# A change to a kernel

A Trainium2 kernel in raw Bass. Each change is traced through the code before it is run; then its result is given, and at the end why.

## The inputs

From the reference program:

~~~python
D_MODEL = 1024
BATCH = 1
SEQ = 256
DEPTH = 2
DEC_BATCH = 8
DEC_SEQ = 16
PAST_LEN = 512
CHUNK = 64
Q_BLOCK = 128
HEAD_DIM = 64
H_SB = 6
H_FOX = 6
H_DSA = 6
MIX_W = 6 * 64
IDX_HEADS = 4
IDX_DIM = 64
TOPK_MAX = 256
N_BRANCH = 3
D_FF = 2816
ROPE_THETA = 10000.0
EPS = 1e-6
FFN_RES = 0.5
N_MOD = 9
N_NORM = 6
SPLIT_SIZES = (3 * MIX_W, 3 * MIX_W, H_FOX, 3 * MIX_W, IDX_HEADS * IDX_DIM, IDX_DIM, IDX_HEADS, N_BRANCH * D_MODEL)
N_IN = 9 * MIX_W + H_FOX + IDX_HEADS * IDX_DIM + IDX_DIM + IDX_HEADS + N_BRANCH * D_MODEL
kernel_name = 'hybrid_streaming_sb_fox_dsa_step'
_drawn_inputs = setup_inputs
def setup_inputs(seed: int = 0) -> dict:
    key = jax.random.key(seed)
    ks = jax.random.split(key, 21)
    def nrm(k, shape):
        return jax.random.normal(k, shape, dtype=jnp.float32)
    kv_sb = (DEPTH, DEC_BATCH, PAST_LEN, H_SB, HEAD_DIM)
    kv_fox = (DEPTH, DEC_BATCH, PAST_LEN, H_FOX, HEAD_DIM)
    kv_dsa = (DEPTH, DEC_BATCH, PAST_LEN, H_DSA, HEAD_DIM)
    return {
        'x_prompt': nrm(ks[0], (BATCH, SEQ, D_MODEL)),
        'x_sample': nrm(ks[1], (DEC_BATCH, DEC_SEQ, D_MODEL)),
        'cache_sb_k': nrm(ks[2], kv_sb),
        'cache_sb_v': nrm(ks[3], kv_sb),
        'cache_fox_k': nrm(ks[4], kv_fox),
        'cache_fox_v': nrm(ks[5], kv_fox),
        'cache_fox_logf': jax.nn.log_sigmoid(1.0 + 0.5 * nrm(ks[6], (DEPTH, DEC_BATCH, PAST_LEN, H_FOX))),
        'cache_dsa_k': nrm(ks[7], kv_dsa),
        'cache_dsa_v': nrm(ks[8], kv_dsa),
        'cache_dsa_kidx': nrm(ks[9], (DEPTH, DEC_BATCH, PAST_LEN, IDX_DIM)),
        'c_prompt': nrm(ks[10], (BATCH, D_MODEL)),
        'c_sample': nrm(ks[11], (DEC_BATCH, D_MODEL)),
        'norm_g': 1.0 + 0.05 * nrm(ks[12], (DEPTH, N_NORM, D_MODEL)),
        'w_ada': nrm(ks[13], (DEPTH, D_MODEL, N_MOD * D_MODEL)) * (0.5 * D_MODEL ** -0.5),
        'b_ada': 0.02 * nrm(ks[14], (DEPTH, N_MOD * D_MODEL)),
        'ffn_w_in': nrm(ks[15], (DEPTH, 2, D_MODEL, 2 * D_FF)) * D_MODEL ** -0.5,
        'ffn_w_out': nrm(ks[16], (DEPTH, 2, D_FF, D_MODEL)) * D_FF ** -0.5,
        'w_in': nrm(ks[17], (DEPTH, D_MODEL, N_IN)) * D_MODEL ** -0.5,
        'b_forget': 1.0 + 0.1 * nrm(ks[18], (DEPTH, H_FOX)),
        'w_branch': nrm(ks[19], (DEPTH, N_BRANCH, MIX_W, D_MODEL)) * MIX_W ** -0.5,
        'w_out': nrm(ks[20], (DEPTH, D_MODEL, D_MODEL)) * D_MODEL ** -0.5,
    }
def setup_inputs(seed=0):
    import zlib
    import numpy as np
    out = dict(_drawn_inputs(seed))
    spreads = {}
    factors = {}
    for name, (base, spread) in spreads.items():
        noise = np.random.default_rng([zlib.crc32(name.encode()), seed]).standard_normal(out[name].shape)
        drawn = base * np.exp(spread * noise) if base else spread * noise
        out[name] = __import__('jax').numpy.asarray(drawn.astype(out[name].dtype))
    for name, factor in factors.items():
        out[name] = (out[name] * factor).astype(out[name].dtype)
    return out
~~~

## The kernel

This version passes the check below. Parts that the changes do not touch are left out, as marked.

~~~python
import concourse.bass as bass
from concourse import mybir
from contextlib import ExitStack, contextmanager
ALU = mybir.AluOpType
ACT = mybir.ActivationFunctionType
AXX = mybir.AxisListType.X
F32 = mybir.dt.float32
P = 128
D = 1024
KD = D // P
NPROMPT = 256
NB = 8
# ... lines 13 to 16 left out
DEPTH = 2
# ... lines 18 to 20 left out
NH = 6
HD = 64
NPAIR = NH // 2
MIX = NH * HD
NBR = 3
SB, FOX, DSA = range(NBR)
IH = 4
FF = 2816
NFF = FF // P
NC = 9
NMOD = 9
# ... lines 32 to 50 left out
N_ADA, N_ADA_FIRST = 18, 4
PAIRS = NFF
PLAIN = 3
SEVENS = PAIRS - PLAIN
# ... lines 55 to 62 stand in the diff
R_GATE = R_PROJ + N_PROJ
R_BRANCH = R_GATE + N_GATE - 1
# ... lines 65 to 75 left out
def program(nc, t):
    with ExitStack() as ctx:
# ... lines 78 to 81 left out
        X = sb("X", KD * T)[:, :].rearrange("p (k t) -> p k t", k=KD)
# ... lines 83 to 85 left out
        QR = sb("QR", 12960)
# ... lines 87 to 94 left out
        MOD = [sb(f"MOD{l}", NMOD * KD * NC)[:, :].rearrange("p (m c) -> p m c", c=NC) for l in range(DEPTH)]
        BG = [sb(f"BG{l}", 120) for l in range(DEPTH)]
        MASKS = sb("MASKS", 3 * 2 * NPROMPT)[:, :].rearrange("p (r q k) -> p r q k", r=3, q=2)
# ... lines 98 to 102 left out
        ZERO = sb("ZERO", KEYS)
# ... lines 104 to 108 left out
        AR = sb("AR", P)
        DMB = sb("DMB", 2 * NPROMPT)[:, :].rearrange("p (q k) -> p q k", q=2)
        ST = sb("ST", 64)
# ... lines 112 to 114 left out
        def big(off, n):
            return BIG[:, off:off + n]
# ... lines 117 to 119 left out
        G = big(0, 24 * T).rearrange("p (j t) -> p j t", t=T)
# ... lines 121 to 132 left out
        TO = [QKTR[:, 0:KF * HALF], QBLKR[:, 0:KF * HALF], QKTR[:, KF * HALF:2 * KF * HALF], HR[:, 0:KF * HALF]]
        TO = [x.rearrange("p (k t) -> p k t", t=HALF) for x in TO]
# ... lines 135 to 140 stand in the diff
        XIN = QKTR[:, 0:KD * 512].rearrange("p (k w) -> p k w", w=512)
        XGATE = QKTR[:, 0:KD * MIX].rearrange("p (k w) -> p k w", w=MIX)
# ... lines 143 to 149 left out
        RL, ISC = qr(QX, 1024), qr(QX + 1024, NPROMPT)
# ... lines 151 to 166 left out
        EP, LP = (qr(i * 1536, 1536).rearrange("p (h k) -> p h k", h=NH) for i in (1, 2))
        ZP = [[qr(o, 768).rearrange("p (h k) -> p h k", h=NPAIR) for o in zs] for zs in ((0, 768), (6144, QX + 1536))]
        PTP = qr(3 * 1536, 1536).rearrange("p (h k q) -> p h k q", h=NH, k=2)
        GB = qr(QX, 1536).rearrange("p (h k) -> p h k", h=NH)
# ... lines 171 to 178 left out
        BX = (BX0, BX1)
# ... lines 180 to 185 left out
        def ring(l, r, k, w):
            s = (l * RINGS + r) % 2
            return RING[:, s * 4096:s * 4096 + k * w].rearrange("p (k w) -> p k w", w=w)
        PS = ctx.enter_context(nc.psum_tensor("PS", [P, 8, 512], F32))
# ... lines 190 to 200 left out
        first_full = [sem(f"first_full{i}") for i in range(N_ADA_FIRST)]
        bg_full, bg_ready, bg_free = sem("bg_full"), sem("bg_ready"), sem("bg_free")
        acc_ready, ar_ready, ada_full = sem("acc_ready"), sem("ar_ready"), sem("ada_full")
        mod_ready, mod_free, coef_ready = sem("mod_ready"), sem("mod_free"), sem("coef_ready")
# ... lines 205 to 210 left out
        po_ready, p1o_copied, po_taken, ysum_ready = sem("prodo_ready"), sem("p1o_copied"), sem("prodo_taken"), sem("ysum_ready")
        gu_ready, eg_ready, gu_free, half_used = sem("gu_ready"), sem("eg_ready"), sem("gu_free"), sem("half_used")
        y_ready, y_free = sems("y_ready"), sems("y_free")
        p_ready, p_free = sem("p_ready"), sem("p_free")
# ... lines 215 to 247 left out
        def chained(eng, chain):
            n = [0]
            def begin():
                settle(eng)
                eng.sem_clear(chain)
                n[0] = 0
            def link(ins):
                n[0] += 1
                ins.then_inc(chain, 1)
                eng.wait_ge(chain, n[0])
# ... lines 258 to 261 left out
        def _(sp):
# ... lines 263 to 266 left out
            sp.dma_start(BIG[1:NC, 0:D], t["c_sample"]).then_inc(in_c, 16)
# ... lines 268 to 271 left out
            def ada_weights(dst, a, full):
                w = t["w_ada"][a // N_ADA].rearrange("(k p) n -> p k n", p=P)
                for k in range(0, KD, 4):
                    sp.dma_start(dst[:, k:k + 4, :], w[:, k:k + 4, bass.ds(a % N_ADA * 512, 512)]).then_inc(full, 16)
# ... lines 276 to 288 left out
            def load_in(l, f, i):
                r = R_IN[f] + i - 1
                load(l, r, ffn_in(l, f, ring(l, r, KD, 512), i))
            def load_out(l, f, mp, half):
                r = R_OUT[f] + 2 * mp + half
                w = t["ffn_w_out"][l, f].rearrange("(k p) n -> p k n", p=P)
                if mp < SEVEN_OUT:
                    j, n = SLAB[half]
                    d = ring(l, r, 2 * n, 256)
                    rows = [(d[:, i * n:(i + 1) * n, :], w[:, i * KF + j:i * KF + j + n]) for i in range(2)]
                else:
                    d = ring(l, r, KF, 256)
                    rows = [(d[:, a:b, :], w[:, half * KF + a:half * KF + b]) for a, b in ((0, 6), (6, KF))]
                load(l, r, [(x, y[:, :, bass.ds(mp * 256, 256)]) for x, y in rows])
            def by_k(l, r, w, col, width, k=KD):
                d = ring(l, r, k, width)
# ... lines 305 to 319 stand in the diff
                        i = (n - 1) // 2
                        sp.wait_ge(gu_ready, gu + n + 1)
                        if 1 <= i <= 8:
# ... lines 323 to 329 stand in the diff
                    mp, half = divmod(blk, 2)
                    if half == 0:
                        sp.wait_ge(half_used, l * 8 + f * 4 + mp + 1)
# ... lines 333 to 340 stand in the diff
                        sp.dma_start(XGATE[:, k:k + 4, :], w[:, k:k + 4, COL_GATE:COL_GATE + MIX]).then_inc(xslot_full, 16)
                elif l + 1 < DEPTH:
                    load_first_in(l + 1, 0)
            def first_two_in(l, f):
                b = 3 * l + 2 * f - 1
                if b < 0:
                    sp.wait_ge(acc_ready, 1)
                elif f == 0:
                    sp.wait_ge(half_used, l * 8)
                else:
                    sp.wait_ge(y_ready[1], b * KD + 4)
                load_in(l, f, 1)
                if b < 0:
                    sp.wait_ge(acc_ready, 2)
                else:
                    sp.wait_ge(y_ready[1], b * KD + KD)
# ... lines 357 to 364 left out
            for l in range(DEPTH):
# ... lines 366 to 368 left out
                for i in range(N_PROJ):
# ... lines 370 to 372 left out
                    elif i == 1:
                        sp.wait_ge(y_ready[1], 3 * l * KD + KD)
                    elif i == 2:
                        sp.wait_ge(p_ready, l * 30 + 4)
                    elif i == 3:
# ... lines 378 to 383 left out
                    else:
# ... lines 385 to 390 stand in the diff
                                         t["cache_fox_logf"][l][:, c * P:c * P + P, :].rearrange("b p h -> p b h")).then_inc(gc_full, 16)
# ... lines 392 to 405 left out
                def gates(g):
                    r = R_GATE + g - 1
                    if g <= 2:
                        sp.wait_ge(p_ready, l * 30 + 24 + 3 * g)
# ... lines 410 to 415 stand in the diff
                sp.wait_ge(is_done, l + 1)
# ... lines 417 to 475 left out
        def _(pe):
            def full(l, r):
                n = l * RINGS + r
                pe.wait_ge(slot_full[n % 2], 32 * (n // 2 + 1))
# ... lines 480 to 503 left out
            def ada_unit(w, bank=6, col=0):
                for k in range(KD):
                    for j in range(4):
                        mm = pe.matmul(PS[32 * j:32 * j + 32, bank, col:col + P], CT[:, k, :], w[:, k, j * P:(j + 1) * P],
                                       start=(k == 0), stop=(k == KD - 1))
                mm.then_inc(acc_ready, 1)
            def ada_turned(a):
# ... lines 511 to 524 stand in the diff
                        return XIN, p
                    return ring(l, R_IN[f] + p // 2 - 1, KD, 512), p % 2
# ... lines 527 to 529 left out
                for p in range(3):
# ... lines 531 to 533 left out
                    if p == 2:
                        full(l, R_IN[f])
# ... lines 536 to 559 left out
                for p in range(PLAIN, PAIRS):
# ... lines 561 to 569 left out
                    bank = 3 * ((p + 1) % 2)
                    def product(bank, g, a, x):
                        for k in range(4):
                            mm = pe.matmul(PS[:, bank, GROUP[g]], a[:, k, :], x[:, k, :], start=(k == 0), stop=(k == 3))
                        return mm
                    product(bank, 0, gate[:, lo], H[:, lo, GROUP[0]])
                    product(bank, 1, gate[:, hi], H[:, hi, GROUP[0]]).then_inc(prod_ready, 1)
# ... lines 577 to 580 left out
                    if pending is not None:
                        pe.wait_ge(ar_ready, pending + 1)
                    product(6, 1, sw[:, 1], TH[:, 1]).then_inc(prod_ready, 1)
                    product(bank + 1, 0, sw[:, 0], TH[:, 0])
                    product(bank + 1, 1, up[:, lo], TH[:, 2]).then_inc(prod_ready, 1)
                    product(bank + 2, 0, sw[:, 2], H[:, hi, GROUP[1]])
                    product(bank + 2, 1, up[:, hi], TH[:, 3]).then_inc(gu_ready, 1)
# ... lines 588 to 602 stand in the diff
                for mp in range(SEVEN_OUT):
                    n = fn * SEVEN_OUT + mp
                    for half in range(2):
                        r = R_OUT[f] + 2 * mp + half
                        j, kn = SLAB[half]
                        full(l, r)
                        w = ring(l, r, 2 * kn, 256)
                        a11, a12, a21, a22 = (w[:, i * kn:(i + 1) * kn, m * P:(m + 1) * P] for m in range(2) for i in range(2))
                        s1, s2, s4 = (x[:, 0:kn * P].rearrange("p (k c) -> p k c", c=P) for x in SO[half])
                        t1, t2, t3, t4 = (x[:, j:j + kn, :] for x in TO)
                        b11, b21, b22 = HID[:, j:j + kn, GROUP[0]], HID[:, KF + j:KF + j + kn, GROUP[0]], HID[:, KF + j:KF + j + kn, GROUP[1]]
                        first = half == 0
                        def product(bank, a, x):
                            for k in range(kn):
                                mm = pe.matmul(PS[:, bank, 0:HALF], a[:, k, :], x[:, k, :],
                                               start=(half == 0 and k == 0), stop=(half == 1 and k == kn - 1))
# ... lines 619 to 627 left out
                        if first and mp:
                            pe.wait_ge(po_taken, 3 * n - 2)
# ... lines 630 to 638 stand in the diff
                            pe.wait_ge(po_taken, 3 * n - 1)
                        product(5, s1, t1)
# ... lines 641 to 643 left out
                        if not first:
                            mm.then_inc(y_ready[0], 2)
# ... lines 646 to 650 left out
                        if first and mp:
                            pe.wait_ge(po_taken, 3 * n)
                        product(1, s4, b22).then_inc(so_free, 1)
# ... lines 654 to 678 stand in the diff
                        for k in range(k2):
                            mm = pe.matmul(PS[:, m + 2, 0:HALF], w[:, k, m * P:(m + 1) * P], HID[:, half * k2 + k, GROUP[1]],
                                           start=(half == 0 and k == 0), stop=(half == 1 and k == k2 - 1))
                            if half == 0 and m == 0 and k == 4:
                                sums(2 * b + 1, 0)
                            if half == 0 and m == 0 and k == 9:
                                mean(2 * b + 1, 0)
                            if half == 1 and m == 0 and k == 9 and b < 5:
                                sums(2 * b + 2, 0)
                            if half == 1 and m == 1 and k == 4 and b < 5:
                                mean(2 * b + 2, 0)
                        if half == 1:
# ... lines 691 to 698 stand in the diff
            pe.wait_ge(bg_full, 64)
            for i in range(DEPTH):
# ... lines 701 to 704 left out
            for a in range(N_ADA_FIRST):
                pe.wait_ge(first_full[a], 32)
                ada_unit(ADA_FIRST[a])
                ada_turned(a)
            pe.wait_ge(bg_free, 2)
            for l in range(DEPTH):
# ... lines 711 to 726 left out
                bank = (4, 5, 3)
                pe.wait_ge(xslot_full, 32 * (3 * l + 2))
                for n in GATE_FIRST:
                    if n == 2:
                        pe.wait_ge(y_free[1], 8 * b + 10)
                    for k in range(KD):
                        if n == 0:
                            pe.wait_ge(h_ready[0], 8 * (b + 1) + k + 1)
                        pe.matmul(PS[:, bank[n], 0:HALF], XGATE[:, k, n * P:(n + 1) * P], H[:, k, GROUP[0]],
# ... lines 736 to 744 left out
                for n in GATE_FIRST:
                    for k in range(KD):
                        if n == 0:
                            pe.wait_ge(h_ready[1], 8 * (b + 1) + k + 1)
# ... lines 749 to 756 stand in the diff
                        pe.wait_ge(logf_ready, l + 1)
# ... lines 758 to 760 left out
                        for tt in range(2):
# ... lines 762 to 767 stand in the diff
                        full(l, r)
                    if taken:
                        pe.wait_ge(gate_taken, l * 24 + taken)
                    w = ring(l, r, KD, MIX)
                    for k in range(KD):
                        mm = pe.matmul(PS[:, bank, 0:T], w[:, k, (n % 3) * P:(n % 3 + 1) * P], H[:, k, :],
# ... lines 774 to 949 left out
                for m in range(KD):
# ... lines 951 to 960 left out
                    mm.then_inc(y_ready[0], 1)
                for m in range(KD):
# ... lines 963 to 976 left out
                    mm.then_inc(y_ready[1], 1)
# ... lines 978 to 996 left out
        def _(act):
            begin, link = chained(act, ach)
            A = nc.scalar.activation
            act.wait_ge(in_c, 32)
            A(BIG[0:NC, D:2 * D], BIG[0:NC, 0:D], ACT.Sigmoid).then_inc(c_act, 1)
            for g in range(6):
                act.wait_ge(xt_ready, g + 1)
                ins = A(X[:, 4 * (g % 2):4 * (g % 2) + 4, (g // 2) * P:(g // 2 + 1) * P],
                        PS[:, g % 2, :].rearrange("p (k t) -> p k t", k=4), ACT.Copy)
                ins.then_inc(xt_free, 1)
# ... lines 1007 to 1012 left out
            def rstd(q, g):
                begin()
                act.wait_ge(ms_ready[g], q + 1)
                link(A(VAR[:, GROUP[g]], PS[:, 6 + g, 0:HALF], ACT.Ln, scale=1.0 / D, bias=EPSC[:, :]))
# ... lines 1017 to 1023 stand in the diff
                    A(h, h, ACT.Identity, scale=MOD[l][:, (3 * i + 1) * KD + k, 0:1],
                      bias=MOD[l][:, 3 * i * KD + k, 0:1]).then_inc(h_ready[g], 1)
            def take_y(b, m, g):
                l, i = divmod(b, 3)
                src = PS[:, (m % 2, 2 + (m % 4 if i == 1 else m % 2))[g], 0:HALF]
                gain = MOD[l][:, (3 * i + 2) * KD + m, 0:1]
                act.wait_ge(y_ready[g], 8 * b + m + 1)
                A(SQ[:, m, GROUP[g]], src, ACT.Square).then_inc(sq_ready[g], 1)
                if g == 0:
                    A(Y[:, m, 0:HALF], src, ACT.Identity, scale=gain).then_inc(y_free[0], 1)
                else:
                    A(Y[:, m, HALF:NPROMPT], src[:, 0:NPROMPT - HALF], ACT.Identity, scale=gain)
                    A(Y[:, m, NPROMPT:T], src[:, NPROMPT - HALF:HALF], ACT.Copy).then_inc(y_free[1], 1)
            def scaled_y(b, m):
# ... lines 1038 to 1041 left out
                for g in range(2):
                    act.wait_ge(sq_ready[g], 8 * (2 * b + 1) + m + 1)
                    y = Y[:, m, PROMPT_PART[g]]
                    A(y, y, ACT.Identity, scale=gain).then_inc(y_free[g], 1)
            def swiglu_in(l, f):
# ... lines 1047 to 1055 left out
                for p in range(PLAIN, PAIRS):
                    act.wait_ge(gu_free, gu + p + 2)
                    act.wait_ge(prod_ready, 3 * ((2 * l + f) * SEVENS + p - PLAIN) + 1)
                    A(P1C[:, p % 2, :], PS[:, 3 * ((p + 1) % 2), 0:HALF], ACT.Copy).then_inc(p1_copied, 1)
                    opened(p)
# ... lines 1061 to 1067 stand in the diff
                    if n:
                        act.wait_ge(po_taken, 3 * n - 1)
                    A(P1O, PS[:, 3, 0:HALF], ACT.Copy).then_inc(p1o_copied, 1)
# ... lines 1071 to 1095 left out
            for l in range(DEPTH):
# ... lines 1097 to 1099 left out
                def projected(n):
# ... lines 1101 to 1103 left out
                    if kind < 9:
                        dst = VT[:, kind // 3, tt, :] if kind % 3 == 2 else QK[:, kind // 3, tt, (kind % 3) * MIX:(kind % 3 + 1) * MIX]
                        A(dst, PS[:, n % 3, 0:MIX], ACT.Copy).then_inc(p_free, 1)
                    else:
# ... lines 1108 to 1113 stand in the diff
                def store(name, r, src):
                    cols = slice(0, MIX) if src is VT else slice(MIX, 2 * MIX)
# ... lines 1116 to 1121 left out
                rstd(2 * b + 2, 1)
                modulate_prompt(b + 1, 1, range(KD))
# ... lines 1124 to 1131 stand in the diff
                        link(A(LF[:, 1, :, :], LF[:, 0, :, :], ACT.Abs))
                        link(A(LF[:, 1, :, :], LF[:, 1, :, :], ACT.Exp, scale=-1.0))
                        A(LF[:, 2, :, :], LF[:, 1, :, :], ACT.Ln, bias=1.0).then_inc(logf_exp, 1)
# ... lines 1135 to 1144 left out
                    if n == 22:
# ... lines 1146 to 1148 left out
                        A(VAR[0:NH, 0:NPROMPT], PS[0:NH, 6, 0:NPROMPT], ACT.Copy).then_inc(gt_copied, 1)
# ... lines 1150 to 1160 left out
                for r in range(NBR):
                    for tt in range(TT):
                        for i in range(2):
                            act.wait_ge(qk_ready, l * 18 + (n + 1))
                            src = PS[:, 3 + n % 2, 0:MIX].rearrange("p (a t) -> p a t", a=NPAIR)
                            if tt < 2:
                                A(QKT[:, r, i, :, tt * P:(tt + 1) * P], src, ACT.Copy).then_inc(qk_free, 1)
                            elif i:
                                A(KNT[r], src, ACT.Copy).then_inc(qk_free, 1)
                            else:
# ... lines 1171 to 1173 left out
                                A(QBLK[64:128, r, :, :, NT:2 * NT], src[64:128], ACT.Copy).then_inc(qk_free, 1)
# ... lines 1175 to 1177 left out
                for tt in range(2):
# ... lines 1179 to 1181 left out
                    A(KITP[:, tt * P:(tt + 1) * P], PS[:, 5 + tt, 2 * P:3 * P], ACT.Copy).then_inc(it_free, 1)
# ... lines 1183 to 1185 left out
                for par in range(2):
                    s = slice(64 * par, 64 * par + 64)
                    for h in range(IH):
                        dst = QIP[s, h, :, NT * par:NT * par + NT]
                        src = PS[s, 5, h * P:(h + 1) * P].rearrange("p (i z t) -> p i z t", z=2, t=NT)[:, :, par, :]
                        ins = A(dst, src, ACT.Copy)
                        if par == 0 or h < IH - 1:
                            link(ins)
                ins.then_inc(it_free, 1)
# ... lines 1195 to 1198 left out
                A(KIT[64:128, :, PAST:KEYS], src[64:128, :, 1, :], ACT.Copy).then_inc(it_free, 1)
                take_gate(GATE_INDEX[2], 2)
                for bp in range(4):
                    act.wait_ge(it_ready, l * 8 + (5 + bp))
                    A(KIT[:, bp, 0:PAST], PS[:, 5 + bp % 2, :], ACT.Copy).then_inc(it_free, 1)
# ... lines 1204 to 1214 left out
                def exponentials(it):
# ... lines 1216 to 1220 left out
                    if r == SB:
                        for i in range(2):
                            link(A(LP[:, i * NPAIR:(i + 1) * NPAIR, :], z[i], ACT.Sigmoid, scale=-1.0))
                        for i in range(2):
                            ins = A(EP[:, i * NPAIR:(i + 1) * NPAIR, :], z[i], ACT.Sigmoid)
                            if i == 0:
                                link(ins)
                    else:
                        for h in range(NH):
                            ins = A(EP[:, h, :], z[h // NPAIR][:, h % NPAIR, :], ACT.Exp, bias=ST[:, p + h:p + h + 1],
# ... lines 1231 to 1233 left out
                    ins.then_inc(e_ready, 1)
# ... lines 1235 to 1238 left out
                for it in range(6):
                    r = it // 2
                    for g in range(3):
                        act.wait_ge(pt_ready, l * 18 + (3 * it + g + 1))
                        A(PTP[:, 2 * g:2 * g + 2, :, :], PS[:, 5 + (3 * it + g) % 2, :].rearrange("p (h k q) -> p h k q", h=2, k=2),
                          ACT.Copy).then_inc(pt_copied, 1)
# ... lines 1245 to 1247 left out
                    A(OT[:, 3 * r:3 * r + 3, (it % 2) * P:(it % 2 + 1) * P],
                      PS[:, 7, 0:MIX].rearrange("p (a q) -> p a q", a=NPAIR), ACT.Copy).then_inc(po_copied, 1)
# ... lines 1250 to 1252 left out
                def turned_keys(s):
# ... lines 1254 to 1257 left out
                    A(KT[s % 2][:, :, PAST:KEYS], KNT[r][:, :, b * NT:(b + 1) * NT], ACT.Copy).then_inc(kt_free, 1)
# ... lines 1259 to 1274 left out
                begin()
# ... lines 1276 to 1280 left out
                for m in range(KD):
                    g = G[:, m::KD, :]
# ... lines 1283 to 1289 stand in the diff
                take_y(b, 0, 1)
# ... lines 1291 to 1307 left out
            def taken_out(tt):
                for g in range(2):
                    n = 2 * tt + g
                    act.wait_ge(xt_ready, 6 + n + 1)
                    A(YOUT[:, tt * D + g * 512:tt * D + g * 512 + 512], PS[:, g, :], ACT.Copy).then_inc(xt_free, 1)
# ... lines 1313 to 1337 left out
        def _(dve):
            begin, link = chained(dve, vch)
# ... lines 1340 to 1389 left out
            def post_norm(b, g):
# ... lines 1391 to 1395 left out
                begin()
                for k in range(KD + 1):
# ... lines 1398 to 1400 left out
                    if k:
                        dve.wait_ge(vch, k)
# ... lines 1403 to 1411 stand in the diff
                V.tensor_tensor(MOD[l][:, m * 4:m * 4 + 4, :], PS[:, 7, 0:P].rearrange("p (m c) -> p m c", c=32)[:, :, 0:NC],
                                BG[l][:, m * 4:m * 4 + 4][..., None].to_broadcast([P, 4, NC]), ALU.add).then_inc(mod_free, 1)
            def coefficients(l, parts, a):
                begin()
                dve.wait_ge(mod_free, a + 2)
                for i, z in parts:
                    m = (3 * i + 1 + z) * KD
                    gain = BG[l][:, 72 + (2 * i + z) * KD:72 + (2 * i + z + 1) * KD][..., None].to_broadcast([P, KD, NC])
                    mod = MOD[l][:, m:m + KD, :]
                    if z == 0:
                        link(V.scalar_tensor_tensor(out=mod, in0=mod, scalar=1.0, in1=gain, op0=ALU.add, op1=ALU.mult))
                    else:
                        link(V.scalar_tensor_tensor(out=mod, in0=mod, scalar=(1.0 if i == 1 else 0.5), in1=gain,
                                                    op0=ALU.mult, op1=ALU.mult))
# ... lines 1426 to 1432 stand in the diff
                    for g in range(2):
                        dve.wait_ge(h_ready[g], 8 * (b + 1) + KD)
                    begin()
# ... lines 1436 to 1442 left out
                def weight_sums(p):
                    n = l * RINGS + R_IN[f] + p // 2 - 1
                    dve.wait_ge(slot_full[n % 2], 32 * (n // 2 + 1))
                    w, jj, sw = ring(l, R_IN[f] + p // 2 - 1, KD, 512), p % 2, SW[:, p % 2]
# ... lines 1447 to 1457 left out
                for p in range(PAIRS):
# ... lines 1459 to 1485 left out
                        V.tensor_tensor(HID[:, p, :], out[:, T:2 * T], FT[:, p % 2, :], ALU.mult).then_inc(gu_free, 1)
# ... lines 1487 to 1493 stand in the diff
                    if p + 2 < PAIRS and p >= 2:
# ... lines 1495 to 1502 stand in the diff
                begin()
# ... lines 1504 to 1508 left out
                ins = V.tensor_tensor(t2, b22, t1, ALU.subtract)
                if j + n == SLAB[1][0]:
                    ins.then_inc(to_ready, 1)
                else:
                    ins.then_inc(vch, 1)
                    dve.wait_ge(vch, 3)
            def out_weight_sums(l, f, q):
# ... lines 1516 to 1521 left out
                w = ring(l, R_OUT[f] + q, 2 * kn, 256)
                a11, a12, a21, a22 = (w[:, i * kn:(i + 1) * kn, m * P:(m + 1) * P] for m in range(2) for i in range(2))
                s1, s2, s4 = (x[:, 0:kn * P].rearrange("p (k c) -> p k c", c=P) for x in SO[q % 2])
                begin()
# ... lines 1526 to 1528 left out
                V.tensor_tensor(s2, s1, a11, ALU.subtract).then_inc(vch, 1)
                dve.wait_ge(vch, 3)
# ... lines 1531 to 1538 stand in the diff
                    V.tensor_tensor(TO[3][:, j:j + n, :], HID[:, KF + j:KF + j + n, GROUP[0]], TO[1][:, j:j + n, :],
# ... lines 1540 to 1555 stand in the diff
                    out = qr(2 * mp * T, 2 * T)
                    begin()
                    dve.wait_ge(p1o_copied, n + 1)
                    dve.wait_ge(po_ready, 3 * n + 2)
                    V.tensor_tensor(out[:, 0:HALF], PS[:, 4, 0:HALF], P1O, ALU.add).then_inc(po_taken, 1)
# ... lines 1561 to 1566 left out
                    V.tensor_tensor(out[:, 3 * HALF:4 * HALF], PS[:, 5, 0:HALF], U43O[:, GROUP[1]], ALU.add).then_inc(po_taken, 1)
                    dve.wait_ge(y_ready[1], 8 * b + 2 * mp + 2)
                    V.tensor_tensor(out[:, HALF:3 * HALF].rearrange("p (g t) -> p g t", g=2), PS[:, 1:3, 0:HALF],
                                    U43O.rearrange("p (g t) -> p g t", g=2), ALU.add).then_inc(po_taken, 1)
                    dve.wait_ge(po_taken, 3 * n + 3)
                    dve.sem_inc(ysum_ready, 1)
                    if mp:
                        for m in (2 * mp - 2, 2 * mp - 1):
# ... lines 1575 to 1585 stand in the diff
                if b < 5:
# ... lines 1587 to 1592 left out
                if b < 5:
                    begin()
# ... lines 1595 to 1620 left out
            for i in range(DEPTH):
                ins = V.tensor_copy(BG[i][:, :], PS[:, 3, i * P:i * P + 120])
            ins.then_inc(bg_free, 1)
# ... lines 1624 to 1632 left out
            for l in range(DEPTH):
# ... lines 1634 to 1657 left out
                begin()
                link(V.memset(GX[0:48, KEYS - 1:KEYS], 0.0))
# ... lines 1660 to 1665 stand in the diff
                for qt in range(2):
                    begin()
# ... lines 1668 to 1671 left out
                    for h in range(1, IH):
                        ins = V.scalar_tensor_tensor(out=ISC, in0=by_parity(RL, h, IH, 256), scalar=w[:, h:h + 1],
                                                     in1=ISC, op0=ALU.mult, op1=ALU.add)
                        link(ins)
# ... lines 1676 to 1693 left out
                def biased(it):
                    r, qt = it // 2, it % 2
                    Z = ZP[it % 2]
# ... lines 1697 to 1701 left out
                    for z in range(2):
                        S = PS[:, 2 * z:2 * z + 2, :].rearrange("p b (h k) -> p (b h) k", h=2)[:, 0:NPAIR, :]
                        bias = (MASKS[:, 0, qt, :], None, DMB[:, qt, :])[r]
                        bias = GB[:, z::2, :] if r == FOX else bias[:, None, :].to_broadcast([P, NPAIR, NPROMPT])
# ... lines 1706 to 1719 left out
                def probs(it):
                    Z = ZP[it % 2]
                    p = 24 * (it % 2)
                    dve.wait_ge(e_ready, l * 6 + (it + 1))
                    if it // 2 == SB:
# ... lines 1725 to 1727 left out
                        for z in range(2):
                            e = EP[:, z * NPAIR:(z + 1) * NPAIR, 0:NPROMPT - 1]
                            ins = V.tensor_tensor(e, e, Z[z][:, :, 0:NPROMPT - 1], ALU.mult)
                            if z == 0:
                                link(ins)
                    else:
                        link(V.reciprocal(ST[:, p + 16:p + 16 + NH], ST[:, p + 8:p + 8 + NH]))
                        ins = V.tensor_tensor(EP, EP, ST[:, p + 16:p + 16 + NH][..., None].to_broadcast([P, NH, NPROMPT]), ALU.mult)
                    ins.then_inc(p_done, 1)
# ... lines 1737 to 1779 left out
                def step(s):
# ... lines 1781 to 1787 left out
                    bias = (ZERO if r == SB else BX[s % 2])[0:96, :].rearrange("p (s k) -> p s k", s=2)
# ... lines 1789 to 1880 left out
~~~

## The check

Each version is built for the chip and then run in the instruction-level simulator with its race detector on. The run must end, and the outputs must be finite and agree with the reference within bounds. A version can fail by a data race, a semaphore race, a deadlock, NaN or inf, wrong values, a read of memory that it has not written, or a refusal by the build. The simulator fills memory that was never written with NaN and refuses most reads of bytes that still belong to an earlier tile.

## Change 1, to the kernel above

~~~diff
--- before.py
+++ after.py
@@ -55,8 +55,10 @@
 KF = NFF // 2
 SLAB = [(0, 6), (6, 5)]
 SEVEN_OUT = 3
-ADA_IN = [3, 5, 6, 8, 9, 11, 12, 14, 15, 17, 18, 20]
-ADA_LAST = [17, 35]
+ADA_PAIR = {(0, 0): (4, 7, 10, 13, 16, 19), (0, 1): (5, 9, 13, 17), (1, 0): (4, 7, 10, 13, 16, 19), (1, 1): ()}
+ADA_BASE = {(0, 0): N_ADA_FIRST, (0, 1): N_ADA, (1, 0): N_ADA + N_ADA_FIRST, (1, 1): 2 * N_ADA}
+ADA_TILE = (6, 9, 12, 15, 18, 21, 24, 27)
+COEF_NORM, COEF_GAIN = (1, 2, 3, 4, 5, 6), (2, 3, 3, 5, 6, 6)
 R_IN = [0, 0]
 R_OUT = [R_IN[0] + N_IN - 1, 0]
 R_PROJ = R_OUT[0] + N_OUT
@@ -135,6 +137,7 @@
         P1O, U2O, U43O = HR[:, 2112:2304], HR[:, 2304:2496], HR[:, 2496:2880]
         TH = OTR[:, 0:4 * 768].rearrange("p (v k t) -> p v k t", v=4, k=KD // 2)
         ADA = qr(8192, KD * 512).rearrange("p (k w) -> p k w", w=512)
+        ADAP = big(5120, KD * 512).rearrange("p (k w) -> p k w", w=512)
         ADA_FIRST = [RING[:, 0:4096], RING[:, 4096:8192], qr(8192, 4096), big(4096, 4096)]
         ADA_FIRST = [a.rearrange("p (k w) -> p k w", w=512) for a in ADA_FIRST]
         BGR = [big(8192 + i * P, P) for i in range(DEPTH)]
@@ -305,15 +308,19 @@
                 h = k // 2
                 return [(d[:, a:b, :], w[:, a:b, bass.ds(col, width)]) for a, b in ((0, h), (h, k))]
             def next_ada(l, f, n):
-                a = ADA_LAST[f] + 1 - (N_ADA, N_ADA - N_ADA_FIRST)[f == 0] + n
-                if l == 0 and a <= ADA_LAST[f]:
+                a = ADA_BASE[l, f] + n
+                if n < len(ADA_PAIR[l, f]):
                     sp.wait_ge(acc_ready, a)
                     ada_weights(ADA, a, ada_full)
+            def proj_ada(l, n):
+                a = l * N_ADA + N_ADA - len(ADA_TILE) + n
+                sp.wait_ge(acc_ready, a)
+                ada_weights(ADAP, a, ada_full)
             def swiglu_weights(l, f):
                 gu = l * 44 + f * 22
                 n_ada = 0
-                if l == 0 and f:
-                    sp.wait_ge(y_ready[1], 16)
+                if ADA_PAIR[l, f] and f:
+                    sp.wait_ge(y_ready[1], (3 * l + 2) * KD)
                 next_ada(l, f, 0)
                 for n in range(PAIRS):
                     if n % 2 == 1:
@@ -323,7 +330,7 @@
                             load_in(l, f, i + 2)
                         elif i > 8:
                             load_out(l, f, 0, i - 9)
-                    if n in ADA_IN:
+                    if n in ADA_PAIR[l, f]:
                         n_ada += 1
                         next_ada(l, f, n_ada)
                 for blk in range(6):
@@ -333,8 +340,6 @@
                     else:
                         sp.wait_ge(y_ready[1], (3 * l + 2 * f) * KD + 2 * mp + 2)
                     load_out(l, f, mp + 1, half)
-                    n_ada += 1
-                    next_ada(l, f, n_ada)
                 if f == 0:
                     w = t["w_in"][l].rearrange("(k p) n -> p k n", p=P)
                     for k in range(0, KD, 4):
@@ -385,6 +390,10 @@
                         d = ring(l, r, KD, NIDX + NH)
                         load(l, r, [(d[:, :, 0:NIDX], w[:, :, COL_IDX:COL_IDX + NIDX]),
                                     (d[:, :, NIDX:NIDX + NH], w[:, :, COL_F:COL_F + NH])])
+                    if i == 1:
+                        proj_ada(l, 0)
+                    elif i >= 4:
+                        proj_ada(l, i - 3)
                     if i == 4:
                         for c in range(PC):
                             sp.dma_start(LFC[:, c * 48:c * 48 + 48].rearrange("p (b h) -> p b h", b=NB),
@@ -410,6 +419,7 @@
                     else:
                         sp.wait_ge(gate_ready, l * 24 + 3 * (g - 1))
                     load(l, r, by_k(l, r, w, COL_GATE + g * MIX, MIX))
+                proj_ada(l, 7)
                 for g in range(1, 4):
                     gates(g)
                 sp.wait_ge(g_stored, l * 32 + 32)
@@ -511,14 +521,14 @@
                 pe.wait_ge(ar_ready, a + 1)
                 pe.wait_ge(mod_free, a + 1)
                 pe.transpose(PS[:, 7, 0:P], AR[:, :], IDENT[:, :]).then_inc(mod_ready, 1)
-            def ada_in_turn(a, bank=6, col=0):
+            def ada_in_turn(a):
                 pe.wait_ge(ada_full, 32 * (a - N_ADA_FIRST + 1))
-                ada_unit(ADA, bank, col)
+                ada_unit(ADA)
             def swiglu_in(l, f):
                 b = 3 * l + 2 * f - 1
                 e = b + 1
                 gu = l * 44 + f * 22
-                a = (N_ADA_FIRST, N_ADA)[f]
+                a = ADA_BASE[l, f]
                 pending = None
                 def pair_weights(p):
                     if p < 2:
@@ -588,15 +598,15 @@
                     if pending is not None:
                         ada_turned(pending)
                         pending = None
-                    if l == 0 and p in ADA_IN:
+                    if p in ADA_PAIR[l, f]:
                         pe.wait_ge(u2_ready, n + 1)
                         ada_in_turn(a)
                         pending = a
                         a += 1
+                if ADA_PAIR[l, f]:
+                    pe.wait_ge(mod_free, a + 1)
             def swiglu_out(l, f):
                 b = 3 * l + 2 * f
-                a = (N_ADA_FIRST, N_ADA)[f] + len(ADA_IN)
-                pending = None
                 k2 = NFF // 2
                 gu = l * 44 + f * 22
                 fn = 2 * l + f
@@ -630,9 +640,6 @@
                         mm = product(4, a12, b21)
                         if not first:
                             mm.then_inc(po_ready, 1)
-                        if pending is not None:
-                            ada_turned(pending)
-                            pending = None
                         pe.wait_ge(so_ready, n * 2 + half + 1)
                         pe.wait_ge(to_ready, 3 * fn + (1 if first else 3))
                         if first and mp:
@@ -654,25 +661,19 @@
                         if first:
                             pe.wait_ge(to_ready, 3 * fn + 2)
                         product(2, a22, t4).then_inc(*((half_used, 1) if first else (y_ready[1], 2)))
-                        if l == 0 and a <= ADA_LAST[f]:
-                            pe.wait_ge(mod_free, a + 1)
-                            ada_in_turn(a, 7, P)
-                            pending = a
-                            a += 1
                 taken = 3 * (fn + 1) * SEVEN_OUT
                 rs = [R_OUT[f] + 6 + half for half in range(2)]
-                for m in range(2):
-                    pe.wait_ge(po_taken, taken - 1 + m)
-                    for half in range(2):
-                        if m == 0:
-                            full(l, rs[half])
-                        w = ring(l, rs[half], k2, 256)
+                for half in range(2):
+                    full(l, rs[half])
+                    w = ring(l, rs[half], k2, 256)
+                    for m in range(2):
+                        if half == 0:
+                            pe.wait_ge(po_taken, taken - 1 + m)
                         for k in range(k2):
                             mm = pe.matmul(PS[:, m, 0:HALF], w[:, k, m * P:(m + 1) * P], HID[:, half * k2 + k, GROUP[0]],
                                            start=(half == 0 and k == 0), stop=(half == 1 and k == k2 - 1))
-                    mm.then_inc(y_ready[0], 1)
-                    if m == 0 and pending is not None:
-                        ada_turned(pending)
+                        if half == 1:
+                            mm.then_inc(y_ready[0], 1)
                 for half in range(2):
                     w = ring(l, rs[half], k2, 256)
                     for m in range(2):
@@ -691,8 +692,6 @@
                             mm.then_inc(y_ready[1], 1)
                     if half == 0:
                         mm.then_inc(half_used, 1)
-                if l == 0:
-                    pe.wait_ge(mod_free, ADA_LAST[f] + 2)
             for g in range(2):
                 sums(0, g)
                 mean(0, g)
@@ -749,8 +748,18 @@
                         mm = pe.matmul(PS[:, bank[n], GROUP[1]], XGATE[:, k, n * P:(n + 1) * P], H[:, k, GROUP[1]],
                                        start=(k == 0), stop=(k == KD - 1))
                     mm.then_inc(gate_ready, 1)
+                a, pending = l * N_ADA + N_ADA - len(ADA_TILE), None
                 for n in range(2, 30):
                     project(n)
+                    if pending is not None:
+                        ada_turned(pending)
+                        pending = None
+                    if n in ADA_TILE:
+                        pe.wait_ge(mod_free, a + 1)
+                        pe.wait_ge(ada_full, 32 * (a - N_ADA_FIRST + 1))
+                        ada_unit(ADAP, 7, P)
+                        pending = a
+                        a += 1
                     if n == 20:
                         pe.wait_ge(gate_taken, l * 24 + 3)
                         pe.wait_ge(gc_full, l * 64 + 64)
@@ -762,6 +771,7 @@
                             mm = pe.transpose(PS[0:NH, 6, tt * P:(tt + 1) * P], LF[:, 0, tt, :], IDENT[:, :])
                         mm.then_inc(gt_ready, 1)
                 pe.wait_ge(p_free, l * 30 + 30 + 3)
+                pe.wait_ge(mod_free, a + 1)
                 def gate_tile(n, bank, taken):
                     r = R_GATE + n // 3 - 1
                     if n % 3 == 0:
@@ -1017,7 +1027,7 @@
                 A(RSTD[:, GROUP[g]], VAR[:, GROUP[g]], ACT.Exp, scale=-0.5).then_inc(rstd_ready[g], 1)
             def modulate_prompt(e, g, ks):
                 l, i = divmod(e, 3)
-                act.wait_ge(coef_ready, (1, 2, 3, 4, 4, 4)[e])
+                act.wait_ge(coef_ready, COEF_NORM[e])
                 for k in ks:
                     act.wait_ge(hs_ready[g], 8 * e + k + 1)
                     h = H[:, k, PROMPT_PART[g]]
@@ -1061,7 +1071,7 @@
             def take_ffn(l, f):
                 b = 3 * l + 2 * f
                 nc.scalar.preload_act_table_set("natural_log_exp_and_others")
-                act.wait_ge(coef_ready, (2, 3, 3, 4, 4, 4)[b])
+                act.wait_ge(coef_ready, COEF_GAIN[b])
                 for mp in range(SEVEN_OUT):
                     n = (2 * l + f) * SEVEN_OUT + mp
                     act.wait_ge(po_ready, 3 * n + 1)
@@ -1108,6 +1118,15 @@
                         begin()
                         link(A(IDX[:, tt, :], PS[:, n % 3, 0:NIDX], ACT.Copy))
                         A(FREG[:, tt, 0:NH], PS[:, n % 3, NIDX:NIDX + NH], ACT.Copy).then_inc(p_free, 1)
+                def conditioned(a):
+                    m = a % N_ADA * 4
+                    act.wait_ge(mod_ready, a + 1)
+                    begin()
+                    for j in range(4):
+                        ins = A(MOD[l][:, m + j, :], PS[:, 7, 32 * j:32 * j + NC], ACT.Identity, bias=BG[l][:, m + j:m + j + 1])
+                        if j < 3:
+                            link(ins)
+                    ins.then_inc(mod_free, 1)
                 def take_gate(n, bank):
                     act.wait_ge(gate_ready, l * 24 + (n + 1))
                     A(G[:, n, :], PS[:, bank, 0:T], ACT.Copy).then_inc(gate_taken, 1)
@@ -1124,8 +1143,17 @@
                 projected(1)
                 for n in GATE_FIRST:
                     take_gate(n, (4, 5, 3)[n])
+                a, pending = l * N_ADA + N_ADA - len(ADA_TILE), None
                 for n in range(2, 30):
                     projected(n)
+                    if pending is not None:
+                        conditioned(pending)
+                        pending = None
+                    if n in ADA_TILE:
+                        act.wait_ge(acc_ready, a + 1)
+                        A(AR[:, :], PS[:, 7, P:2 * P], ACT.Copy).then_inc(ar_ready, 1)
+                        pending = a
+                        a += 1
                     if n == 11:
                         act.wait_ge(logf_arg, l + 1)
                         begin()
@@ -1283,7 +1311,7 @@
                     A(g, g, ACT.Sigmoid).then_inc(gate_open, 1)
                 b = 3 * l + 1
                 nc.scalar.preload_act_table_set("natural_log_exp_and_others")
-                act.wait_ge(coef_ready, (2, 3, 3, 4, 4, 4)[b])
+                act.wait_ge(coef_ready, COEF_GAIN[b])
                 for m in range(KD):
                     take_y(b, m, 0)
                 rstd(2 * b + 1, 0)
@@ -1403,9 +1431,9 @@
                         x = X[:, k - 1, GROUP[g]]
                         V.tensor_tensor(x, x, Y[:, k - 1, GROUP[g]], ALU.add).then_inc(x_ready[g], 1)
                 dve.wait_ge(x_ready[g], 8 * b + 16)
-            def ada_rows(a, col=None):
+            def ada_rows(a):
                 dve.wait_ge(acc_ready, a + 1)
-                V.tensor_copy(AR[:, :], PS[:, 6, 0:P] if col is None else PS[:, 7, col:col + P]).then_inc(ar_ready, 1)
+                V.tensor_copy(AR[:, :], PS[:, 6, 0:P]).then_inc(ar_ready, 1)
             def ada_columns(a):
                 l, m = divmod(a, N_ADA)
                 dve.wait_ge(mod_ready, a + 1)
@@ -1426,7 +1454,7 @@
                 dve.sem_inc(coef_ready, 1)
             def swiglu_in(l, f):
                 gu = l * 44 + f * 22
-                a = (N_ADA_FIRST, N_ADA)[f]
+                a = ADA_BASE[l, f]
                 pending = None
                 b = 3 * l + 2 * f - 1
                 def token_sums():
@@ -1487,7 +1515,7 @@
                     if pending is not None:
                         ada_columns(pending)
                         pending = None
-                    if l == 0 and p in ADA_IN:
+                    if p in ADA_PAIR[l, f]:
                         ada_rows(a)
                         pending = a
                         a += 1
@@ -1495,8 +1523,10 @@
                         weight_sums(p + 2)
                     if p == PAIRS - 2:
                         out_weight_sums(l, f, 0)
-                if l == 0 and f == 0:
-                    coefficients(0, ((0, 1), (1, 0)), a - 1)
+                if f == 0:
+                    coefficients(l, ((0, 1), (1, 0)), a - 1)
+                elif l + 1 < DEPTH:
+                    coefficients(l + 1, ((0, 0),), a - 1)
                 dve.wait_ge(gu_free, gu + 25)
             def hidden_sums(l, f, j, n):
                 dve.wait_ge(gu_free, l * 44 + f * 22 + KF + j + n + 3)
@@ -1531,8 +1561,6 @@
                 V.tensor_tensor(s4, a12, s2, ALU.subtract).then_inc(so_ready, 1)
             def swiglu_out(l, f):
                 b = 3 * l + 2 * f
-                a = (N_ADA_FIRST, N_ADA)[f] + len(ADA_IN)
-                pending = None
                 fn = 2 * l + f
                 hidden_sums(l, f, KF - 1, 1)
                 for j, n in SLAB:
@@ -1540,16 +1568,8 @@
                                     ALU.subtract).then_inc(to_ready, 1)
                 for q in range(2 * SEVEN_OUT):
                     mp, half = divmod(q, 2)
-                    if pending is not None:
-                        ada_rows(pending, P)
                     if q + 1 < 2 * SEVEN_OUT:
                         out_weight_sums(l, f, q + 1)
-                    if pending is not None:
-                        ada_columns(pending)
-                        pending = None
-                    if l == 0 and a <= ADA_LAST[f]:
-                        pending = a
-                        a += 1
                     if half == 0:
                         continue
                     n = fn * SEVEN_OUT + mp
@@ -1575,11 +1595,6 @@
                             scale_y(b, m)
                 for m in (2 * SEVEN_OUT - 2, 2 * SEVEN_OUT - 1):
                     scale_y(b, m)
-                if pending is not None:
-                    ada_rows(pending, P)
-                    ada_columns(pending)
-                if l == 0:
-                    coefficients(f, (((1, 1), (2, 0), (2, 1)), [(i, z) for i in range(3) for z in range(2)])[f], ADA_LAST[f])
             def boundary(b):
                 sums(2 * b + 1, 0)
                 post_norm(b, 0)
@@ -1660,6 +1675,7 @@
                 reverse_scan(GX[0:48, 0:KEYS - 1], GS[0:48, 1:KEYS], ZERO[0:48, 1:KEYS], 0).then_inc(g_ready, 1)
                 link(V.memset(RSTD[0:NH, NPROMPT - 1:NPROMPT], 0.0))
                 reverse_scan(RSTD[0:NH, 0:NPROMPT - 1], VAR[0:NH, 1:NPROMPT], ZERO[0:NH, 1:NPROMPT], 0).then_inc(g_ready, 1)
+                coefficients(l, ((1, 1), (2, 0), (2, 1)), (l + 1) * N_ADA - 1)
                 dve.wait_ge(qk_free, l * 18 + 20)
                 dve.wait_ge(stored, l * 208 + 208)
                 V.memset(QIP, 0.0).then_inc(qip_zero, 1)
~~~

### Trace

1. Hunks in diff order.
- Tables: `ADA_PAIR`, `ADA_BASE`, `ADA_TILE`, `COEF_NORM`, `COEF_GAIN` replace `ADA_IN`, `ADA_LAST`.
- `ADAP = big(5120, 4096)`, a new view of BIG.
- Sync queue: `next_ada` is rebased, `proj_ada` is added, the loads in the out phase go, and projection loads come at i=1, i>=4 and before `gates`.
- PE: units run in pairs of (0,0), (0,1), (1,0), with a `mod_free` wait at the end of `swiglu_in`. The out-phase units go, and the plain output loop is turned half-outer. The projection loop gains units in bank 7, columns P:2P.
- ACT: coefficient tables, new `conditioned`, and AR copies at `ADA_TILE`.
- DVE: `ada_rows` loses `col`, pair tests change, `coefficients` calls move, and the out-phase work goes.

2. Unit numbers. (0,0) has base 4 and six units, 4..9. Layer 0 tiles start at 18-8=10 and run 10..17. (0,1) runs 18..21, (1,0) runs 22..27, and layer 1 tiles start at 36-8=28 and run 28..35. All 36 units occur once, in order, on the sync queue and on PE.

3. Are coefficients made after their columns? Modulation m occupies units 2m and 2m+1. Units 4..9 give modulations 2,3,4, so `((0, 1), (1, 0))` has its gain and scale. Units 10..17 give 5..8, for `((1, 1), (2, 0), (2, 1))`. Units 18..21 give layer 1's 0 and 1, for `((0, 0),)`. `coef_ready` thus counts 1 (the first call), 2, 3, 4, 5, 6. `COEF_NORM` asks 1..6 for e=0..5. `COEF_GAIN` asks 2,3,3,5,6,6 for b=0..5. Each names the count that makes its column. `coefficients` waits `mod_free, a + 2`, and a unit a leaves `mod_free` at a+2, since PE's own wait before unit a's transpose is a+1. The calls in the diff pass a-1 or `(l + 1) * N_ADA - 1`, the last unit each time.

4. Does `ada_full` stay exact? PE waits 32*(a-3). Unit 4 asks 32 and unit 10 asks 224: six earlier units of 32, plus its own. ADAP and ADA share the semaphore, but each load waits `acc_ready, a`, so unit a-1's matmuls and its full count precede it. No two units' loads are in flight together, so the Trainium skill's warning about DMAs sharing a semaphore does not bite.

5. Pair loads on (0,0). Load 0 precedes the loop, and n=4,7,10,13,16 load units 5..9. At n=19 `n_ada`=6 fails `n < len(...)`. (0,1): n=5,9,13 load 19..21. PE takes unit 4 at p=4 with the first load there already, so the queue's wait for `acc_ready` 5 at n=4 ends. The last unit, at p=19, is turned at p=20, and DVE's columns come at p=20. PE's closing `wait_ge(mod_free, a + 1)` with a=10 asks 11 = 9+2. For (1,1) the tuple is empty and nothing runs.

6. ADA in QR 8192..12288 for (1,0) has no `y_ready` wait. Is a reader still there? `acc_ready` 22 means unit 21, the last ADA reader, finished. The attention users of layer 0 were passed by the wait for `y_ready[1]` 16 before (0,1). The out buffers printed use `qr(2 * mp * T, 2 * T)`, below 2304. Some QR names are left out, but the passing version already loaded ADA through (0,1)'s pair and out phases.

7. ADAP, BIG 5120..9216. Former contents: `proj_ada(l, 0)` follows `y_ready[1], 3*l*KD + KD` at i=1, so the second feed-forward matmuls of block 3l are over. Against G: `G = big(0, 24 * T)` ends at 9216, so ADAP covers part of tile 13 and tiles 14..23. Tiles taken before the loop are `GATE_FIRST`, whose bank table has three entries, so indices 0..2, floats 0..1152. Later gates are produced by PE after tile 29. PE completes matmuls in program order, so unit 17's or 35's reads are over before `gate_ready` releases an ACT write. Other BIG views are left out; no printed one is live here.

8. Projection load timing. i=1 loads the first tile unit. i=4..9 load the next six and `proj_ada(l, 7)` the eighth, if N_PROJ is 10 (30 tiles of three). Load 1 needs `acc_ready` 11, the unit at n=6; load 2 needs the unit at n=9. Load 6 needs the unit at n=21 and load 7 the unit at n=24. Ring slots alternate, so from i=3 on the load at i serves tiles 3i.. and can be issued once tiles 3(i-2).. end. For i=5, tiles 9..11 end and the unit at n=9 ran on load 1, given at i=4. No load waits for a tile that needs that load. `gates(1)` comes after load 7, and its tiles run after n=27.

9. PE/ACT exchange, unit 10. PE: project(6), wait `mod_free` 11 and `ada_full` 224, unit into bank 7 columns 128:256. ACT: projected(6), wait `acc_ready` 11, copy to AR, `ar_ready` 11. PE: project(7), wait `ar_ready` 11, transpose to bank 7 columns 0:128, `mod_ready` 11. ACT: projected(7), `conditioned(10)`, `mod_free` 12. PE's unit at n=9 waits for 12. The last, at n=27, is turned at n=28, and PE's wait is 19. No cycle: project(7) needs only older `p_free`.

10. Can PE and ACT meet in bank 7? The transpose follows the copy through `ar_ready`, and the next unit follows all four reads through `mod_free`, whose increment sits on the last and whose first three are linked. The earlier ACT read of bank 7, `rstd(..., 1)`, precedes `h_ready`, which PE used. At n=20 one target bank is unseen (758 to 760), but the wait on `gate_taken` fits banks 3..5; LF's transposes go to bank 6.

11. Two engines now increment `ar_ready` and `mod_free`. DVE stops at unit 9 before PE passes `mod_free` 11; ACT's first increment needs PE's unit 10. DVE resumes with unit 18 after `mod_free` 19. The increments are one chain, so no wait can be met in two ways.

12. `conditioned` operands: destination `[P, 9]` SBUF fp32, source fp32 PSUM columns 32j..32j+8, bias `BG[l]` `[P, 1]`, m+j at most 71. DVE wrote BG before `bg_free`, which PE awaited before any projection. This equals DVE's tensor add. Identity is also used around it.

13. Plain output loop. Half 0 opens bank 0 and bank 1, then half 1 closes both. They are different banks, so a start flag clears neither other group. The `po_taken` waits taken-1 and taken still precede the first write of each bank, and DVE's third increment needs only `y_ready[1]` counts given earlier. `y_ready[0]` still rises once per m.

14. DVE's new `coefficients` call waits for `mod_free` 19 after the reverse scans. ACT reaches it at n=28 without a printed DVE result after `gt_copied`; PE's tiles need `p_free` from ACT. The raw shift columns ACT wrote are covered for DVE by that same wait.

15. The riskiest new access is the DMA into ADAP over BIG. It is closed by `y_ready[1], 3 * l * KD + KD` before it and PE order before the late G tiles. No printed line yields a fault. What remains is the unseen BIG and QR views. The forecast is a pass.

Verdict before the run: it passes the check (chance of passing: 82 in 100).

### Result

The version passed the check. It also gave the right result on a Trainium2 chip.

## Why change 1 passed

A near version failed with a data race:

~~~text
RaceCondition: Single-core race (core 0)
READ(QR) without proper synchronization with prior op WRITE(QR) which is Activation instruction #182, but this READ is only synchronized with Activation instructions through #179.
Prior Instruction I-12501 : ACT Activation wait:S[p_ready]>=10 out=[dt.float32@QR_set+9216:[[12960, 128], [1, 384]]] in=[dt.float32@PS_set:[[4096, 128], [1, 384]], 0, 1, 0] func=ActivationFunctionType.Copy  update:S[p_free]++1
[cut]
~~~

From that version to this one:

~~~diff
--- before.py
+++ after.py
@@ -522,7 +522,7 @@
                 pe.wait_ge(mod_free, a + 1)
                 pe.transpose(PS[:, 7, 0:P], AR[:, :], IDENT[:, :]).then_inc(mod_ready, 1)
-            def ada_in_turn(a, bank=6, col=0):
+            def ada_in_turn(a):
                 pe.wait_ge(ada_full, 32 * (a - N_ADA_FIRST + 1))
-                ada_unit(ADA, bank, col)
+                ada_unit(ADA)
             def swiglu_in(l, f):
                 b = 3 * l + 2 * f - 1
@@ -757,5 +757,6 @@
                     if n in ADA_TILE:
                         pe.wait_ge(mod_free, a + 1)
-                        ada_in_turn(a, 7, P)
+                        pe.wait_ge(ada_full, 32 * (a - N_ADA_FIRST + 1))
+                        ada_unit(ADAP, 7, P)
                         pending = a
                         a += 1
~~~

The easiest place to break is the weight view that PE reads during the projections. `ADA = qr(8192, KD * 512)` spans QR columns 8192 to 12288, and ACT is filling QR with projection results at that time. This version calls `ada_unit(ADAP, 7, P)`, and `ADAP = big(5120, KD * 512)` lies in BIG, where `proj_ada` loads the weights.

The near version called `ada_in_turn(a, 7, P)`, which reads ADA although the load went to ADAP. Its message names an ACT Copy, waiting `p_ready`>=10, that writes QR columns 9216 to 9600, inside ADA. That is tile 9, a projection result. The reader is cut off; it is likely the unit PE issues at n=9, since that unit's waits on `mod_free` and `ada_full` do not cover this copy. It also reads weights never loaded for that unit.

The rule, from the message, is that a read must be ordered after the earlier write of the same bytes. ADAP avoids the overlap. In BIG, the loads follow `sp.wait_ge(y_ready[1], 3 * l * KD + KD)`, and the G tiles over ADAP are written only after PE's later matmuls. The Trainium skill's TensorEngine page says matmuls complete in program order. In the pair loop ADA is still safe, because no projection result is then being written.

The trace in hindsight. Step 7 decided it: it placed ADAP at BIG 5120 to 9216 and closed the `y_ready[1]` wait before the load and PE order before the late gate tiles. The trace covered BIG but never set ADA's QR columns against ACT's projection copies, which is the hazard the near version hit, so its reasons are incomplete there. Steps 6, 7, 8, 9 and 10 rested partly on left-out lines: other QR and BIG views, N_PROJ, the body of `project`, and the bank at n=20. The result settles those doubts for the simulator, and the chip run gave right values.

To carry over. When weight matmuls move into another phase, check that the view PE reads is the one the load fills, and that no other engine writes that view's columns in that phase without being ordered against those reads.
